# A change to a kernel

A Trainium2 kernel in raw Bass. Each change is traced through the code before it is run; then its result is given, and at the end why.

## The inputs

From the reference program:

~~~python
D_MODEL = 1024
BATCH = 1
SEQ = 1024
DEPTH = 1
CHUNK = 64
N_LEFT_CHUNKS = 8
LEFT = N_LEFT_CHUNKS * CHUNK
BAND = (N_LEFT_CHUNKS + 1) * CHUNK
ATTN_HEADS = 8
HEAD_DIM = 64
D_ATTN = ATTN_HEADS * HEAD_DIM
MAX_REL = 256
N_REL = 2 * MAX_REL + 1
D_CONV = D_MODEL - D_ATTN
CONV_WIDTH = 31
N_BRANCHES = 2
D_IN = 2 * D_CONV + 3 * D_ATTN + N_BRANCHES * D_MODEL
N_EXPERTS = 16
N_GROUPS = 4
EXPERTS_PER_GROUP = N_EXPERTS // N_GROUPS
TOP_K = 2
D_FF_EXPERT = 512
ALPHA = (2.0 * DEPTH) ** 0.25
BETA = (8.0 * DEPTH) ** -0.25
LN_EPS = 1e-5
kernel_name = "hybrid_conv_chunkattn_grouped_moe_deepnorm"
_drawn_inputs = setup_inputs
def setup_inputs(seed: int = 0) -> dict:
    key = jax.random.key(seed)
    ks = jax.random.split(key, 24)
    L, D = DEPTH, D_MODEL
    nrm = lambda k, shape, s: jax.random.normal(k, shape, jnp.float32) * s
    return {
        "x": nrm(ks[0], (BATCH, SEQ, D), 1.0),
        "w_in": nrm(ks[1], (L, D, D_IN), D ** -0.5),
        "b_in": nrm(ks[2], (L, D_IN), 0.02),
        "w_dw": nrm(ks[3], (L, CONV_WIDTH, D_CONV), CONV_WIDTH ** -0.5),
        "b_dw": nrm(ks[4], (L, D_CONV), 0.02),
        "ln_conv_g": 1.0 + nrm(ks[5], (L, D_CONV), 0.02),
        "ln_conv_b": nrm(ks[6], (L, D_CONV), 0.02),
        "w_conv_out": nrm(ks[7], (L, D_CONV, D), D_CONV ** -0.5),
        "rel_bias": nrm(ks[8], (L, ATTN_HEADS, N_REL), 0.1),
        "w_attn_out": nrm(ks[9], (L, D_ATTN, D), D_ATTN ** -0.5),
        "w_o": nrm(ks[10], (L, D, D), BETA * D ** -0.5),
        "b_o": nrm(ks[11], (L, D), 0.02),
        "ln1_g": 1.0 + nrm(ks[12], (L, D), 0.02),
        "ln1_b": nrm(ks[13], (L, D), 0.02),
        "w_router": nrm(ks[14], (D, N_EXPERTS), D ** -0.5),
        "b_router": nrm(ks[15], (N_EXPERTS,), 0.01),
        "w_gate_up": nrm(ks[16], (L, N_EXPERTS, D, 2 * D_FF_EXPERT), D ** -0.5),
        "w_down": nrm(ks[17], (L, N_EXPERTS, D_FF_EXPERT, D), BETA * D_FF_EXPERT ** -0.5),
        "ln2_g": 1.0 + nrm(ks[18], (L, D), 0.02),
        "ln2_b": nrm(ks[19], (L, D), 0.02),
    }
def setup_inputs(seed=0):
    import zlib
    import numpy as np
    out = dict(_drawn_inputs(seed))
    spreads = {}
    factors = {'b_in': 3.246,
     'b_dw': 3.32,
     'ln_conv_g': 4.58,
     'ln_conv_b': 8.0,
     'rel_bias': 5.346,
     'ln2_g': 8.47,
     'ln2_b': 8.262,
     'b_router': 3.111}
    for name, (base, spread) in spreads.items():
        noise = np.random.default_rng([zlib.crc32(name.encode()), seed]).standard_normal(out[name].shape)
        drawn = base * np.exp(spread * noise) if base else spread * noise
        out[name] = __import__('jax').numpy.asarray(drawn.astype(out[name].dtype))
    for name, factor in factors.items():
        out[name] = (out[name] * factor).astype(out[name].dtype)
    return out
~~~

## The kernel

This version passes the check below. Parts that the changes do not touch are left out, as marked.

~~~python
import numpy as np
import concourse.bass as bass
from concourse import mybir
from contextlib import ExitStack
F32 = mybir.dt.float32
F32R = mybir.dt.float32r
I32 = mybir.dt.int32
U32 = mybir.dt.uint32
ALU = mybir.AluOpType
ACT = mybir.ActivationFunctionType
AX = mybir.AxisListType
P = 128
D = 1024
SEQ = 1024
KC = D // P
TT = SEQ // P
HALF = 512
DC = 512
CB = DC // P
# ... lines 20 to 24 left out
BANDW = BANDT * P
SCALE = HD ** -0.5
NE, NGRP, EPG = 16, 4, 4
FF = 512
FC = FF // P
MAX_TILES = NE + (2 * SEQ - 1) // P
TAB = 32
WROWS = KC + FC
ALPHA = 2.0 ** 0.25
EPS = 1e-5
MASKED = -1e30
RING, RAWS = 4, 2
# ... lines 37 to 42 left out
def block_columns():
# ... lines 44 to 51 left out
        cols += [gc + j, ga + j, o + j]
    cols += [wo + j for j in range(KC)]
# ... lines 54 to 66 stand in the diff
    c[:, C_EARLIER:C_EARLIER + 16] = np.tril(np.ones((4, 4)), -1).ravel()
    return c
# ... lines 69 to 75 stand in the diff
        arena = ctx.enter_context(nc.sbuf_tensor("arena", [P, ARENA], mybir.dt.uint8))
        base = nc.sbuf_base - ARENA
        KB = 1024
        def at(name, shape, dt, kb):
            size = int(np.prod(shape[1:])) * 4
            assert kb * KB + size <= ARENA, name
            return nc.alloc_sbuf_tensor_at(name, shape, dt, offset=base + int(kb * KB))
# ... lines 83 to 96 left out
        bias = at("bias", [P, 2, BANDW], F32, 184.5)
# ... lines 98 to 100 left out
        tapped = at("tapped", [P, SEQ], F32, 116)
# ... lines 102 to 116 left out
        x1 = at("x1", [P, TT, D], F32, 170)
        bo_b = at("bo_b", [P, D], F32, 152.5)
        g1_b = at("g1_b", [P, D], F32, 156.5)
        b1_b = at("b1_b", [P, D], F32, 160.5)
        wh2 = at("wh2", [P, 4, KC, P], F32R, 120)
        wl2 = at("wl2", [P, 4, KC, P], F32R, 136)
        x1t = at("x1t", [P, KC, P], F32, 164.5)
        cst = at("cst", [P, C_REST], F32, 152.5)
# ... lines 125 to 131 stand in the diff
        gu_l = at("gu_l", [P, 2, KC, 1024], F32R, 64)
        gu_raw = at("gu_raw", [P, 2, KC, 1024], F32, 64)
        dn_h = at("dn_h", [P, FC, 1024], F32R, 128)
        dn_l = at("dn_l", [P, FC, 1024], F32R, 144)
        dn_raw = at("dn_raw", [P, FC, 1024], F32, 160)
        xg = at("xg", [P, D], F32, 176)
        xgh = at("xgh", [P, D], F32R, 180)
        xgl = at("xgl", [P, D], F32R, 184)
        hb = at("hb", [P, FF], F32, 188)
        hbh = at("hbh", [P, FF], F32R, 190)
# ... lines 142 to 152 stand in the diff
            t = at(name, shape, dt, small)
            small += -(-int(np.prod(shape[1:])) * 4 // 32) * 32 / KB
            return t
        b_in_t = tiny("b_in_t", [P, 36])
# ... lines 157 to 162 stand in the diff
        rinv = tiny("rinv", [P, 2])
        st6 = tiny("st6", [P, 2, 6])
        mv = tiny("mv", [P, TT, 2])
# ... lines 166 to 174 stand in the diff
        rows_i = tiny("rows_i", [P, NE], I32)
        br_b = tiny("br_b", [P, NE])
        ident_t = tiny("ident_t", [P, P])
        ident = ident_t[:]
        ps = ctx.enter_context(nc.psum_tensor("ps", [P, 8, HALF], F32))
        psf = ps[:, :, :].rearrange("p b n -> p (b n)")
        def sem(name):
            return ctx.enter_context(nc.semaphore(name))
        x_in = [sem(f"x_in{k}") for k in range(KC)]
        par_in = sem("par_in")
        raw_in = [sem(f"raw_in{r}") for r in range(RAWS)]
# ... lines 186 to 205 left out
        xres_in = [sem(f"xres_in{i}") for i in range(TT)]
        lnp_in = sem("lnp_in"); xres_ok = sem("xres_ok"); tap_p = sem("tap_p"); zero_ok = sem("zero_ok"); zero_out = sem("zero_out")
# ... lines 208 to 214 stand in the diff
            s, r = divmod(n - N_GLU, N_SEG)
            if 0 <= s < 2 and r < 2:
                eng.wait_ge(v_done, TT * (s + 1))
            elif n >= FIRST_WO:
                eng.wait_ge(wo_done, TT)
            else:
                eng.wait_ge(blk_used, blk(n))
# ... lines 222 to 231 left out
        with nc.Block() as block:
            @block.sync
            def _(sp):
# ... lines 235 to 248 left out
                sp.dma_start(ident, consts[:, C_ID:C_ID + P]).then_inc(par_in, 16)
# ... lines 250 to 253 left out
                after = {N_GLU + 6: 1, N_GLU + N_SEG + 4: 2, FIRST_OUT: 3}
                for n in range(RAWS, FIRST_WO + 4 + RAWS):
# ... lines 256 to 265 stand in the diff
                for t in range(TT):
                    if t == 3:
                        sp.wait_ge(m_lo, KC)
                    sp.dma_start(x1[:, t, :], x[P * t:P * t + P, :]).then_inc(xres_in[t], 16)
                for n in range(FIRST_WO + 4 + RAWS, N_BLOCKS):
                    load_block(n)
                sp.wait_ge(xres_ok, TT)
                sp.dma_start(cst[:], consts[:, C_TRI:C_WIDTH]).then_inc(wr_in, 16)
                sp.dma_start(wr_t[:], w_r).then_inc(wr_in, 16)
                sp.dma_start(br_b[:], b_r.partition_broadcast(P)).then_inc(wr_in, 16)
                sp.wait_ge(wo_done, TT)
                moe_parts["load_expert_0"](sp)
# ... lines 278 to 288 stand in the diff
                    hi, lo = (wh2[:, own], wl2[:, own]) if own >= 0 else (wh[:, n % RING], wl[:, n % RING])
                    pool.wait_ge(raw_in[n % RAWS], 16 * (n // RAWS + 1))
# ... lines 291 to 294 left out
                    pool.tensor_scalar(hi, raw[:, n % RAWS], 1.0, 1.0, ALU.mult, ALU.mult).then_inc(w_hi, 1)
                    pool.wait_ge(w_hi, n + 1)
                    pool.tensor_tensor(lo, raw[:, n % RAWS], hi, ALU.subtract).then_inc(w_lo, 1)
                def conv_taps(j, k0, k1):
                    pool.wait_ge(u_ready, j + 1)
                    for k in range(k0, k1):
                        tap, w = u[:, j, k:k + SEQ], dw_t[:, j, k:k + 1]
                        if k == 0:
                            pool.tensor_scalar(cv[:, j, :], tap, w, cpar[:, 0, j:j + 1], ALU.mult, ALU.add).then_inc(conv_p, 1)
                        else:
                            if k > 1:
                                pool.wait_ge(conv_p, k)
                            pool.tensor_scalar(tapped[:], tap, w, 1.0, ALU.mult, ALU.mult).then_inc(tap_p, 1)
                            pool.wait_ge(tap_p, k)
                            pool.wait_ge(conv_p, k)
                            pool.tensor_tensor(cv[:, j, :], cv[:, j, :], tapped[:], ALU.add).then_inc(conv_p, 1)
# ... lines 311 to 317 stand in the diff
                    split_block(N_GLU + 5 + 2 * i)
                for n in range(N_GLU + 10, FIRST_WO + 4):
# ... lines 320 to 324 left out
            def _(pe):
# ... lines 326 to 329 left out
                def weights_left(n, bank):
                    pe.wait_ge(w_lo, n + 1)
                    s = n % RING
                    for k in range(KC):
                        if n == 0:
                            pe.wait_ge(x_lo, k + 1)
                        for h in range(2):
                            c = slice(HALF * h, HALF * h + HALF)
                            last = mm3(ps[:, bank + h, :], wh[:, s, k], wl[:, s, k], xh[:, k, c], xl[:, k, c],
                                       k == 0, k == KC - 1)
                    return last
                for j in range(CB):
                    if j >= 2:
                        pe.wait_ge(u_ready, j - 1)
                    bank = 4 * (j % 2)
                    weights_left(2 * j, bank).then_inc(blk_used, 1)
                    weights_left(2 * j + 1, bank + 2).then_inc(blk_used, 1)
                def project_v(s):
# ... lines 348 to 350 left out
                    for t in range(TT):
# ... lines 352 to 359 left out
                        for k in range(KC):
                            last = mm3(ps[:, 4 + t % 4, 0:2 * P], xh[:, k, c], xl[:, k, c],
                                       wh[:, r:r + 2, k, :], wl[:, r:r + 2, k, :], k == 0, k == KC - 1)
                        last.then_inc(v_done, 1)
                def project_qk(b):
# ... lines 365 to 367 left out
                    for i in range(2):
                        pe.wait_ge(w_lo, n + i + 1)
                        r = (n + i) % RING
                        for h in range(2):
                            c = slice(HALF * h, HALF * h + HALF)
                            for k in range(KC):
                                last = mm3(ps[:, 2 * i + h, :], wh[:, r, k], wl[:, r, k], xh[:, k, c], xl[:, k, c],
                                           k == 0, k == KC - 1)
                            last.then_inc(blk_used if h else qk_half, 1)
                def scores(n, h):
# ... lines 378 to 383 left out
                    for k0 in range(0, nt * P, HALF):
                        w = min(HALF, nt * P - k0)
                        kk = slice(P * kt + k0, P * kt + k0 + w)
                        last = mm3(ps[:, 2 * h + k0 // HALF, 0:w], qh[r, q], ql[r, q], kh[r, kk], kl[r, kk], True, True)
# ... lines 388 to 498 left out
            def _(act):
# ... lines 500 to 586 left out
                for j in range(CB + 1):
                    if j < CB:
# ... lines 589 to 591 left out
                        act.activation(act_u[j % 2][:], cv[:, j, :], ACT.Silu, scale=cpar[:, 1, j:j + 1],
                                       bias=cpar[:, 2, j:j + 1]).then_inc(silu_done, 1)
# ... lines 594 to 609 left out
                for j in range(KC):
                    src = mixa if j < 4 else mixb
                    act.activation(mh[:, j, :], src[:, j % 4, :], ACT.Copy).then_inc(m_hi, 1)
                for t in range(TT + 1):
                    if t < TT:
                        act.wait_ge(st_ok, t + 1)
                        act.activation(rstd[:, t:t + 1], mv[:, t, 1:2], ACT.Sqrt, bias=eps[:]).then_inc(sd_ok, 1)
# ... lines 617 to 619 left out
            @block.vector
            def _(dve):
# ... lines 622 to 628 stand in the diff
                    a = 4 * (j % 2)
                    dve.scalar_tensor_tensor(out=u[:, j, PAD:], in0=psf[:, HALF * a:HALF * a + SEQ],
                                             scalar=b_in_t[:, j:j + 1], in1=sig[:, j % 2, :],
                                             op0=ALU.add, op1=ALU.mult).then_inc(u_ready, 1)
                def conv_taps(j, k0, k1):
                    dve.wait_ge(u_ready, j + 1)
                    for k in range(k0, k1):
                        tap, w = u[:, j, k:k + SEQ], dw_t[:, j, k:k + 1]
                        if k == 0:
                            dve.tensor_scalar(cv[:, j, :], tap, w, cpar[:, 0, j:j + 1], ALU.mult, ALU.add).then_inc(conv_d, 1)
# ... lines 639 to 671 left out
                def transposed_lo(n):
                    for j in range(chunks(n % TT)):
                        bank, cols, w = chunk(n, j)
# ... lines 675 to 777 left out
                for g in range(2):
                    for t in range(TT):
# ... lines 780 to 783 left out
                        dve.wait_ge(wo_done, i + 1)
                        if g == 0:
                            dve.wait_ge(xres_ok, t + 1)
                        dve.tensor_tensor(x1[:, t, c], x1[:, t, c], ps[:, i % 4, :], ALU.add).then_inc(wo_add, 1)
                        if g:
                            dve.wait_ge(wo_add, i + 1)
                            finish_row(t)
                moe_parts["vector"](dve)
# ... lines 792 to 824 stand in the diff
    by_te = lambda a: a.rearrange("p (t e) -> p t e", e=NE)
    by_g = lambda a: a.rearrange("p (g e) -> p g e", e=EPG)
    prob, t1, both, rk, pick0, pick1, pos, tot = (rt[:, i, :] for i in range(8))
    picks = (pick0, pick1)
    s8 = rt[:, 8, :].rearrange("p (i n) -> p i n", n=16)
    s32 = rt[:, 9, :].rearrange("p (i n) -> p i n", n=32)
    def load(eng, row, i):
        return eng.value_load(tab[0:1, row, bass.ds(i, 1)], min_val=0, max_val=NE - 1 if row == T_E else 1)
    def ends(eng):
        total = eng.value_load(cum_i[0:1, NE - 1:NE], min_val=NE, max_val=MAX_TILES)
        end2 = eng.value_load(ends_i[0:1, 0:1], min_val=NE - 2, max_val=MAX_TILES - 2)
        end1 = eng.value_load(ends_i[0:1, 1:2], min_val=NE - 1, max_val=MAX_TILES - 1)
        return total, end2, end1
    def when(eng, row, i, static, then):
        if static is not None:
            if static:
                then()
            return
        flag = load(eng, row, i)
        with eng.If(flag > 0):
            then()
        eng.nop()
    def split_gu(i):
        return True if isinstance(i, int) and i == 0 else None
    def split_dn(i):
        return {0: False, 1: True}.get(i) if isinstance(i, int) else None
    def load_gu(sp, e, par, rows_before=None):
        for j in range(4):
# ... lines 853 to 856 left out
            sp.dma_start(gu_raw[:, par, 2 * j:2 * j + 2, :], wexp[e][:, 2 * j:2 * j + 2, :]).then_inc(gu_in[j], 16)
    def load_dn(sp, e):
        sp.dma_start(dn_raw[:], wexp[e][:, KC:WROWS, :]).then_inc(dn_in, 16)
    def sync_part(sp):
        sp.wait_ge(wo_done, 2 * TT)
        load_gu(sp, 1, 1)
        sp.wait_ge(lg_done, TT)
        sp.wait_ge(x1_out, 16 * TT)
        load_dn(sp, 0)
        sp.wait_ge(ids_done, 2)
        sp.wait_ge(tables, 1)
        for e in range(1, NE):
# ... lines 869 to 894 stand in the diff
            pool.wait_ge(idc, i + 1)
            pool.sem_inc(id_set, 1)
# ... lines 897 to 909 stand in the diff
        step(1, False)
        step(2)
        with pool.Fori(3, MAX_TILES) as i:
# ... lines 913 to 929 stand in the diff
                pool.wait_ge(f_ln, t + 1)
                pool.tensor_tensor(xf[:, t, :], xf[:, t, :], g2_b[:], ALU.mult).then_inc(f_gp, 1)
                pool.wait_ge(f_gp, POOL_G.index(t) + 1)
            else:
                pool.wait_ge(f_g, t + 1 - sum(r < t for r in POOL_G))
            pool.tensor_tensor(xf[:, t, :], xf[:, t, :], b2_b[:], ALU.add).then_inc(f_ok, 1)
    def transpose_x1(pe, t):
        pe.wait_ge(x1_ok, t + 1)
        if t:
            pe.wait_ge(xt_rc, t)
        for k in range(KC):
            last = pe.transpose(psf[:, 4 * HALF + P * k:4 * HALF + P * k + P], x1[:, t, P * k:P * k + P], ident)
        last.then_inc(xt_r, 1)
    def logits(pe, t):
# ... lines 944 to 946 left out
        for k in range(KC):
            last = pe.matmul(ps[:, 6, NE * t:NE * t + NE], x1t[:, k, :], wr_t[:, k, :], start=k == 0, stop=k == KC - 1)
        last.then_inc(lg_done, 1)
# ... lines 950 to 953 left out
    def tensor_part(pe):
        pe.wait_ge(m_ready, 1)
        pe.matmul(ps[:, 3, 0:P], tri, both, start=True, stop=True)
        pe.matmul(ps[:, 4, 0:P], ones[:], both, start=True, stop=True).then_inc(pos_done, 1)
# ... lines 958 to 964 stand in the diff
        total, end2, end1 = ends(pe)
        def transpose_x(i):
            pe.wait_ge(gath, i * 16 + 16)
            if not (isinstance(i, int) and i == 0):
                pe.wait_ge(tx_lo, i)
            for k in range(KC):
                last = pe.transpose(psf[:, P * k:P * k + P], xg[:, P * k:P * k + P], ident)
            last.then_inc(tx_done, 1)
        def up(i):
# ... lines 974 to 980 stand in the diff
                               gu_h[:, bass.ds(par, 1), k, c], gu_l[:, bass.ds(par, 1), k, c], k == 0, k == KC - 1)
                if k % 2:
                    last.then_inc(gu_rows, 1)
        def transpose_h(i):
# ... lines 985 to 987 left out
            for k in range(FC):
                last = pe.transpose(ps[:, 4, P * k:P * k + P], hb[:, P * k:P * k + P], ident)
            last.then_inc(th_done, 1)
# ... lines 991 to 997 stand in the diff
                for h in range(2):
                    c = slice(HALF * h, HALF * h + HALF)
                    last = mm3(pe, ps[:, 6 + h, :], hbh[:, P * k:P * k + P], hbl[:, P * k:P * k + P],
                               dn_h[:, k, c], dn_l[:, k, c], k == 0, k == FC - 1)
            last.then_inc(dn_done, 1)
# ... lines 1003 to 1017 left out
            pe.nop()
# ... lines 1019 to 1035 stand in the diff
            act.wait_ge(lg_done, t)
        act.activation(x1t[:, :, :].rearrange("p k c -> p (k c)"), psf[:, 4 * HALF:6 * HALF], ACT.Copy).then_inc(xt_rc, 1)
    def scalar_part(act):
        act.wait_ge(r_exp_in, 1)
        act.activation(prob, prob, ACT.Exp).then_inc(r_exp, 1)
        def gu_high(e, par, rows):
            for k in rows:
                act.wait_ge(gu_in[k // 2], e * 16 + 16)
                act.activation(gu_h[:, par, k, :], gu_raw[:, par, k, :], ACT.Copy).then_inc(gu_hi, 1)
        act.wait_ge(wo_done, 2 * TT)
# ... lines 1046 to 1048 left out
        total, end2, end1 = ends(act)
# ... lines 1050 to 1054 left out
        def down_rows(i, first=False, before=None):
            e = 0 if first else load(act, T_E, i - 1)
            act.wait_ge(dn_in, e * 16 + 16)
            if not first:
                act.wait_ge(dn_done, i - 1 if before is None else before)
            for k in range(FC):
                act.activation(dn_h[:, k, :], dn_raw[:, k, :], ACT.Copy).then_inc(dn_hi, 1)
# ... lines 1062 to 1066 left out
        def gate_rows(i, rows):
            e, par = load(act, T_E, i), load(act, T_NEXT, i)
            gu_high(e + 1, bass.ds(par, 1), rows)
# ... lines 1070 to 1074 left out
        def step(i):
            first = isinstance(i, int) and i == 0
# ... lines 1077 to 1085 left out
        with act.Fori(3, MAX_TILES) as i:
            with act.If(i < total):
                step(i)
# ... lines 1089 to 1101 stand in the diff
    def vector_part(dve):
        count = [0]
        V = nc.vector
        def link(ins):
            count[0] += 1
            ins.then_inc(rchain, 1)
            dve.wait_ge(rchain, count[0])
        def over(a, n, m):
            return a.unsqueeze(2).broadcast_to([P, n, m])
# ... lines 1111 to 1125 left out
        top = s8[:, 0, 0:TT]
# ... lines 1127 to 1133 left out
        link(V.scalar_tensor_tensor(out=t1, in0=rk, scalar=1.5, in1=p, op0=ALU.is_lt, op1=ALU.mult))
        gs, gr = s32[:, 0, :], s32[:, 1, :]
        link(V.reduce_sum(gs, by_g(t1), AX.X))
        rank(gr, gs, 8, big[:, 0:128], big[:, 128:256])
        link(V.tensor_scalar(gr, gr, 0.5, None, ALU.is_lt))
        for c, pick in enumerate(picks):
# ... lines 1140 to 1145 stand in the diff
        n_e, nt, cum, base = (s8[:, i, :] for i in range(1, 5))
        link(V.reduce_sum(n_e, tot_et, AX.X))
        cmp7 = big[:, 0:NE * 7].rearrange("p (e k) -> p e k", k=7)
        link(V.tensor_tensor(cmp7, over(n_e, NE, 7), thr.unsqueeze(1).broadcast_to([P, NE, 7]), ALU.is_gt))
# ... lines 1150 to 1160 left out
        for c, pick in enumerate(picks):
            hi, lo, q = s8[:, 5, 0:TT], s8[:, 6, 0:TT], s8[:, 7, 0:TT]
            link(V.tensor_tensor(t1, pick, pos, ALU.mult))
            link(V.reduce_sum(lo, by_te(t1), AX.X))
            link(V.tensor_tensor(by_te(t1), by_te(pick), base.unsqueeze(1).broadcast_to([P, TT, NE]), ALU.mult))
            link(V.reduce_sum(hi, by_te(t1), AX.X))
            c8 = big[:, 0:TT * 7].rearrange("p (t k) -> p t k", k=7)
            link(V.tensor_tensor(c8, over(lo, TT, 7), thr.unsqueeze(1).broadcast_to([P, TT, 7]), ALU.is_ge))
# ... lines 1169 to 1178 stand in the diff
        et, fst, fl = s32[:, 0, :], s32[:, 1, :], s32[:, 2, :]
        ie = big[:, 0:TAB * NE].rearrange("p (i e) -> p i e", e=NE)
        link(V.tensor_tensor(ie, over(iota[:, 0:TAB], TAB, NE), cum.unsqueeze(1).broadcast_to([P, TAB, NE]), ALU.is_ge))
        link(V.reduce_sum(et, ie, AX.X))
# ... lines 1183 to 1189 left out
        link(V.tensor_copy(tab[:, T_SPLIT_DN, 1:TAB], fst[:, 0:TAB - 1]))
        link(V.scalar_tensor_tensor(out=tab[:, T_SPLIT_GU, :], in0=et, scalar=NE - 1.5, in1=fst, op0=ALU.is_lt, op1=ALU.mult))
        link(V.tensor_scalar(rows_i[:], cum, -1.0, 4.0, ALU.add, ALU.mult))
        link(V.tensor_scalar(ends_i[:, 0:1], cum[:, NE - 1:NE], -2.0, None, ALU.add))
# ... lines 1194 to 1206 stand in the diff
            dve.wait_ge(tx_hi, i + 1)
# ... lines 1208 to 1230 stand in the diff
            when(dve, T_SPLIT_DN, i, split_dn(i), lambda: down_rows(i, static and i == 1))
            if not (static and i < 2):
# ... lines 1233 to 1239 stand in the diff
        with dve.Fori(3, MAX_TILES) as i:
            with dve.If(i < total):
                step(i)
            dve.nop()
        when(dve, T_SPLIT_DN, total, None, lambda: down_rows(total))
# ... lines 1245 to 1257 stand in the diff
            dve.bn_aggr(mv[:, t, :], st6[:]).then_inc(f_mv, 1)
        def normalise(t):
            dve.wait_ge(f_sd, t + 1)
            dve.reciprocal(rstd[:, t:t + 1], rstd[:, t:t + 1]).then_inc(f_rs, 1)
            dve.wait_ge(f_rs, t + 1)
            dve.scalar_tensor_tensor(out=nmr[:, t:t + 1], in0=mv[:, t, 0:1], scalar=-1.0, in1=rstd[:, t:t + 1],
                                     op0=ALU.mult, op1=ALU.mult).then_inc(f_nm, 1)
        def scale_row(t):
            dve.wait_ge(f_ln, t + 1)
            dve.tensor_tensor(xf[:, t, :], xf[:, t, :], g2_b[:], ALU.mult).then_inc(f_g, 1)
# ... lines 1268 to 1274 stand in the diff
                scale_row(t - 2)
        dve.wait_ge(f_g, TT - len(POOL_G))
        dve.wait_ge(f_ok, TT - 1)
        dve.tensor_tensor(xf[:, TT - 1, :], xf[:, TT - 1, :], b2_b[:], ALU.add).then_inc(f_ok, 1)
# ... lines 1279 to 1281 left out
def laid_out(x, w_in, b_in, w_dw, b_dw, ln_conv_g, ln_conv_b, w_conv_out, rel_bias, w_attn_out, w_o, b_o,
# ... lines 1283 to 1290 left out
    wexp = np.concatenate([np.asarray(w_gate_up)[0].reshape(NE, KC, P, 2 * FF), np.asarray(w_down)[0].reshape(NE, FC, P, D)], 1)
# ... lines 1292 to 1312 left out
~~~

## The check

Each version is built for the chip and then run in the instruction-level simulator with its race detector on. The run must end, and the outputs must be finite and agree with the reference within bounds. A version can fail by a data race, a semaphore race, a deadlock, NaN or inf, wrong values, a read of memory that it has not written, or a refusal by the build. The simulator fills memory that was never written with NaN and refuses most reads of bytes that still belong to an earlier tile.

## Change 1, to the kernel above

~~~diff
--- before.py
+++ after.py
@@ -54,13 +54,15 @@
     return cols
 C_ID, C_TRI, C_IOTA, C_TOK, C_THR, C_UPTO, C_BEFORE, C_EARLIER = 0, 128, 256, 384, 392, 400, 656, 720
 C_WIDTH = 736
+C_SPARE = C_THR + 7
 C_REST = C_WIDTH - C_TRI
 def constants():
     c = np.zeros((P, C_WIDTH), np.float32)
     c[:, C_ID:C_ID + P] = np.eye(P)
     c[:, C_TRI:C_TRI + P] = np.triu(np.ones((P, P)), 1)
     c[:, C_IOTA:C_IOTA + P] = np.arange(P)[None, :]
-    c[:, C_TOK:C_TOK + TT] = np.arange(P)[:, None] + P * np.arange(TT)[None, :]
+    c[:, C_TOK:C_TOK + TT] = 1 + np.arange(P)[:, None] + P * np.arange(TT)[None, :]
+    c[:, C_SPARE] = 1 + SEQ + np.arange(P)
     c[:, C_THR:C_THR + 7] = P * np.arange(1, 8)[None, :]
     c[:, C_UPTO:C_UPTO + NE * NE] = np.tril(np.ones((NE, NE))).ravel()
     c[:, C_BEFORE:C_BEFORE + TT * TT] = np.tril(np.ones((TT, TT)), -1).ravel()
@@ -69,7 +71,7 @@
 def encoder_layer(nc, xT, x, wblk, b_in, dw, dwb, lncg, lncb, relb, b_o, ln1_g, ln1_b,
                   w_r, b_r, wexp, ln2_g, ln2_b, consts, out):
     x1_dram = nc.dram_tensor("x1_rows", (SEQ, D), F32, kind="Internal").ap()
-    y_dram = nc.dram_tensor("y_slots", (MAX_TILES * P, D), F32, kind="Internal").ap()
+    acc_dram = nc.dram_tensor("acc_rows", (SEQ + P, D), F32, kind="Internal").ap()
     ctx = ExitStack()
     with ctx:
         ARENA = 207 * 1024 + 512
@@ -125,7 +127,7 @@
         wr_t = at("wr_t", [P, KC, NE], F32, 155)
         ones = at("ones", [P, P], F32, 155.5)
         hot_a = at("hot_a", [P, 2, TT, P], F32, 128)
-        hot_b = at("hot_b", [P, 2, TT, TAB], F32, 136)
+        hot_b = at("hot_b", [P, 2, TT, 2, TAB], F32, 147)
         rt = at("rt", [P, 10, P], F32, 138)
         big = at("big", [P, TT * NE * TT], F32, 143)
         gu_h = at("gu_h", [P, 2, KC, 1024], F32R, 0)
@@ -142,11 +144,8 @@
         hbl = at("hbl", [P, FF], F32R, 192)
         ys = at("ys", [P, D], F32, 194)
         xf = at("xf", [P, TT, D], F32, 0)
-        y1 = at("y1", [P, TT, D], F32, 32)
-        y2 = at("y2", [P, TT, D], F32, 64)
         g2_b = at("g2_b", [P, D], F32, 96)
         b2_b = at("b2_b", [P, D], F32, 100)
-        diag = at("diag", [P, 2, TT, P], F32, 104)
         small = 204.5
         def tiny(name, shape, dt=F32):
             nonlocal small
@@ -157,6 +156,7 @@
         cpar = tiny("cpar", [P, 3, CB])
         dw_t = tiny("dw_t", [P, CB, CW])
         eps = tiny("eps", [P, 1])
+        eps2 = tiny("eps2", [P, 1])
         mx = tiny("mx", [P, 2])
         nmx = tiny("nmx", [P, 2])
         rs = tiny("rs", [P, 2])
@@ -166,9 +166,11 @@
         rstd = tiny("rstd", [P, TT])
         nmr = tiny("nmr", [P, TT])
         wgt = tiny("wgt", [P, 2, TT])
-        slot_i = tiny("slot_i", [P, 2, TT], I32)
         ids_i = tiny("ids_i", [P, TAB], I32)
         id_now = tiny("id_now", [P, 1], I32)
+        to_i = tiny("to_i", [P, TAB], I32)
+        to_now = tiny("to_now", [P, 1], I32)
+        w_slot = tiny("w_slot", [P, TAB])
         tab = tiny("tab", [P, 5, TAB], I32)
         cum_i = tiny("cum_i", [P, NE], I32)
         ends_i = tiny("ends_i", [P, 2], I32)
@@ -208,7 +210,7 @@
         wo_done = sem("wo_done"); wo_add = sem("wo_add")
         st_ok = sem("st_ok"); var_ok = sem("var_ok"); sd_ok = sem("sd_ok"); rst_ok = sem("rst_ok")
         ln_g = sem("ln_g"); x1_ok = sem("x1_ok")
-        x1_out = sem("x1_out"); wr_in = sem("wr_in")
+        x1_out = sem("x1_out"); acc_out = sem("acc_out"); wr_in = sem("wr_in")
         def blk(n):
             return n + 1 - sum(2 for s in range(2) if n > N_GLU + N_SEG * s)
         def wait_used(eng, n):
@@ -256,10 +258,9 @@
                     load_block(n)
                     if n in after:
                         load_bias(after[n])
-                    for i in range(NE + 2 * (n - RAWS), min(NE + 2 * (n - RAWS) + 2, MAX_TILES)):
-                        if i == NE:
-                            sp.wait_ge(zero_ok, 1)
-                        sp.dma_start(y_dram[P * i:P * i + P, :], tapped[:]).then_inc(zero_out, 16)
+                    if n == RAWS:
+                        sp.wait_ge(zero_ok, 1)
+                        sp.dma_start(acc_dram[SEQ:SEQ + P, :], tapped[:]).then_inc(zero_out, 16)
                 sp.wait_ge(blk_used, blk(FIRST_WO - 1))
                 for dst, src in ((bo_b, b_o), (g1_b, ln1_g), (b1_b, ln1_b)):
                     sp.dma_start(dst[:], src.partition_broadcast(P)).then_inc(lnp_in, 16)
@@ -278,11 +279,13 @@
                 for t in range(TT):
                     sp.wait_ge(x1_ok, t + 1)
                     sp.dma_start(x1_dram[P * t:P * t + P, :], x1[:, t, :]).then_inc(x1_out, 16)
+                    sp.dma_start(acc_dram[P * t:P * t + P, :], x1[:, t, :]).then_inc(acc_out, 16)
                 moe_parts["sync"](sp)
             @block.gpsimd
             def _(pool):
                 pool.memset(tapped[:], 0.0).then_inc(zero_ok, 1)
                 pool.memset(eps[:], EPS).then_inc(init_p, 1)
+                pool.memset(eps2[:], EPS / ALPHA ** 2).then_inc(init_p, 1)
                 pool.memset(u[:, :, 0:PAD], 0.0).then_inc(init_p, 1)
                 def split_block(n):
                     own = n - FIRST_WO - RING
@@ -311,7 +314,7 @@
                 for n in range(N_GLU + 4):
                     split_block(n)
                 pool.wait_ge(par_in, 96)
-                pool.wait_ge(zero_out, 16 * (MAX_TILES - NE))
+                pool.wait_ge(zero_out, 16)
                 for i in range(3):
                     conv_taps(CB - 1, 10 * i, min(10 * i + 10 + i // 2, CW))
                     split_block(N_GLU + 4 + 2 * i)
@@ -622,7 +625,7 @@
                 for k in range(KC):
                     dve.wait_ge(x_hi, k + 1)
                     dve.tensor_tensor(xl[:, k, :], xraw[:, k, :], xh[:, k, :], ALU.subtract).then_inc(x_lo, 1)
-                dve.wait_ge(init_p, 2)
+                dve.wait_ge(init_p, 3)
                 dve.wait_ge(par_in, 96)
                 def glu(j):
                     dve.wait_ge(sig_ready, j + 1)
@@ -792,33 +795,34 @@
     return nc
 T_E, T_PAR, T_NEXT, T_SPLIT_DN, T_SPLIT_GU = range(5)
 POOL_G = (1, 3, 5)
+POOL_GU, POOL_DN = (2, 5, 7), (1, 3)
 def moe(nc, sem, m):
     (x1, x1t, hot_a, hot_b, wr_t, ones, rt, big, gu_h, gu_l, gu_raw, dn_h, dn_l, dn_raw, xg, xgh, xgl, hb, hbh, hbl, ys,
-     xf, y1, y2, diag, g2_b, b2_b, cst, eps, st6, mv, rstd, nmr, wgt, slot_i, ids_i, id_now, tab, cum_i, ends_i, rows_i, br_b,
+     xf, g2_b, b2_b, cst, eps2, st6, mv, rstd, nmr, wgt, ids_i, id_now, to_i, to_now, w_slot, tab, cum_i, ends_i, rows_i, br_b,
      ps, psf, ident) = (m[k] for k in (
          "x1 x1t hot_a hot_b wr_t ones rt big gu_h gu_l gu_raw dn_h dn_l dn_raw xg xgh xgl hb hbh hbl ys "
-         "xf y1 y2 diag g2_b b2_b cst eps st6 mv rstd nmr wgt slot_i ids_i id_now tab cum_i ends_i rows_i br_b "
+         "xf g2_b b2_b cst eps2 st6 mv rstd nmr wgt ids_i id_now to_i to_now w_slot tab cum_i ends_i rows_i br_b "
          "ps psf ident").split())
-    wexp, ln2_g, ln2_b, out, x1_dram, y_dram = (m[k] for k in "wexp ln2_g ln2_b out x1_dram y_dram".split())
-    wr_in, wo_done, x1_ok, x1_out, xres_ok = (m[k] for k in "wr_in wo_done x1_ok x1_out xres_ok".split())
+    wexp, ln2_g, ln2_b, out, x1_dram, acc_dram = (m[k] for k in "wexp ln2_g ln2_b out x1_dram acc_dram".split())
+    wr_in, wo_done, x1_ok, x1_out, acc_out, xres_ok = (m[k] for k in "wr_in wo_done x1_ok x1_out acc_out xres_ok".split())
     gu_in = [sem(f"gu_in{j}") for j in range(4)]; dn_in = sem("dn_in")
-    gu_hi = sem("gu_hi"); gu_lo = sem("gu_lo")
-    dn_hi = sem("dn_hi"); dn_lo = sem("dn_lo")
+    gu_hi = sem("gu_hi"); gu_lo_d = sem("gu_lo_d"); gu_lo_p = sem("gu_lo_p")
+    dn_hi = sem("dn_hi"); dn_lo_d = sem("dn_lo_d"); dn_lo_p = sem("dn_lo_p")
     xt_r = sem("xt_r"); xt_rc = sem("xt_rc"); lg_done = sem("lg_done")
     rchain = sem("rchain"); r_exp = sem("r_exp"); r_exp_in = sem("r_exp_in")
     m_ready = sem("m_ready"); pos_done = sem("pos_done"); hot = sem("hot"); ids_done = sem("ids_done")
     tables = sem("tables"); ids_ok = sem("ids_ok")
-    idc = sem("idc"); id_set = sem("id_set"); gath = sem("gath")
+    idc = sem("idc"); toc = sem("toc"); slots_ok = sem("slots_ok"); id_set = sem("id_set"); gath = sem("gath")
     tx_done = sem("tx_done"); tx_hi = sem("tx_hi"); tx_lo = sem("tx_lo"); gu_rows = sem("gu_rows")
     silu_ok = sem("silu_ok"); h_ok = sem("h_ok")
     th_done = sem("th_done"); th_hi = sem("th_hi"); th_lo = sem("th_lo"); dn_done = sem("dn_done")
     y_ok = sem("y_ok"); y_out = sem("y_out")
-    ln2_in = sem("ln2_in"); xf_in = [sem(f"xf_in{i}") for i in range(TT)]; y_in = [sem(f"y_in{i}") for i in range(TT)]
-    f_diag = sem("f_diag"); f_sum = sem("f_sum"); f_gp = sem("f_gp"); f_b = sem("f_b"); f_st = sem("f_st"); f_mv = sem("f_mv"); f_sd = sem("f_sd")
+    ln2_in = sem("ln2_in"); xf_in = [sem(f"xf_in{i}") for i in range(TT)]
+    f_gp = sem("f_gp"); f_st = sem("f_st"); f_mv = sem("f_mv"); f_sd = sem("f_sd")
     f_rs = sem("f_rs"); f_nm = sem("f_nm"); f_ln = sem("f_ln"); f_g = sem("f_g"); f_ok = sem("f_ok"); f_out = sem("f_out")
     def const(c, n):
         return cst[:, c - C_TRI:c - C_TRI + n]
-    tri, iota, tok, thr = const(C_TRI, P), const(C_IOTA, P), const(C_TOK, TT), const(C_THR, 7)
+    tri, iota, tok, thr, spare = const(C_TRI, P), const(C_IOTA, P), const(C_TOK, TT), const(C_THR, 7), const(C_SPARE, 1)
     upto = const(C_UPTO, NE * NE).rearrange("p (a b) -> p a b", b=NE)
     before = const(C_BEFORE, TT * TT).rearrange("p (a b) -> p a b", b=TT)
     earlier = const(C_EARLIER, 16).rearrange("p (a b) -> p a b", b=4)
@@ -869,26 +873,34 @@
             if e + 1 < NE:
                 load_gu(sp, e + 1, (e + 1) % 2,
                         sp.value_load(rows_i[0:1, e - 1:e], min_val=0, max_val=4 * MAX_TILES - 4))
-            sp.wait_ge(dn_lo, FC * e)
+            sp.wait_ge(dn_lo_d, 2 * e)
+            sp.wait_ge(dn_lo_p, 2 * e)
             load_dn(sp, e)
         total = sp.value_load(cum_i[0:1, NE - 1:NE], min_val=NE, max_val=MAX_TILES)
         sp.wait_ge(gu_rows, 4 * total)
         sp.dma_start(g2_b[:], ln2_g.partition_broadcast(P)).then_inc(ln2_in, 16)
         sp.dma_start(b2_b[:], ln2_b.partition_broadcast(P)).then_inc(ln2_in, 16)
+        sp.wait_ge(y_out, total * 16)
         for t in range(TT):
-            sp.dma_start(xf[:, t, :], x1_dram[P * t:P * t + P, :]).then_inc(xf_in[t], 16)
+            sp.dma_start(xf[:, t, :], acc_dram[P * t:P * t + P, :]).then_inc(xf_in[t], 16)
         for t in range(TT):
             sp.wait_ge(f_ok, t + 1)
             sp.dma_start(out[P * t:P * t + P, :], xf[:, t, :]).then_inc(f_out, 16)
         sp.wait_ge(f_out, 16 * TT)
-    def gu_low(eng, e, par):
+    def dn_low(eng, e, rows, done):
+        for k in rows:
+            eng.wait_ge(dn_hi, e * 4 + (k + 1))
+            eng.tensor_tensor(dn_l[:, k, :], dn_raw[:, k, :], dn_h[:, k, :], ALU.subtract).then_inc(done, 1)
+    def gu_low(eng, e, par, rows, done):
+        for k in rows:
+            eng.wait_ge(gu_hi, e * 8 + (k + 1))
+            eng.tensor_tensor(gu_l[:, par, k, :], gu_raw[:, par, k, :], gu_h[:, par, k, :], ALU.subtract).then_inc(done, 1)
+    def pool_part(pool):
         for k in range(KC):
-            eng.wait_ge(gu_hi, e * KC + (k + 1))
-            eng.tensor_tensor(gu_l[:, par, k, :], gu_raw[:, par, k, :], gu_h[:, par, k, :], ALU.subtract).then_inc(gu_lo, 1)
-    def pool_part(pool):
-        gu_low(pool, 0, 0)
+            gu_low(pool, 0, 0, (k,), gu_lo_p if k in POOL_GU else gu_lo_d)
         pool.wait_ge(ids_ok, 1)
         pool.wait_ge(x1_out, 16 * TT)
+        pool.wait_ge(acc_out, 16 * TT)
         pool.wait_ge(xt_r, TT)
         def gather(i):
             pool.tensor_copy(id_now[:], ids_i[:, i:i + 1] if isinstance(i, int) else ids_i[:, bass.ds(i, 1)]).then_inc(idc, 1)
@@ -897,13 +909,26 @@
             pool.indirect_dma_start(out=xg[:], out_offset=None, in_=x1_dram,
                                     in_offset=bass.IndirectOffsetOnAxis(ap=id_now[:, 0:1], axis=0)).then_inc(gath, 16)
         def store(i):
+            pool.tensor_copy(to_now[:], to_i[:, i:i + 1] if isinstance(i, int) else to_i[:, bass.ds(i, 1)]).then_inc(toc, 1)
+            pool.wait_ge(toc, i + 1)
             pool.wait_ge(y_ok, i + 1)
-            pool.dma_start(y_dram[bass.ds(i * P, P), :], ys[:]).then_inc(y_out, 16)
+            pool.indirect_dma_start(out=acc_dram, out_offset=bass.IndirectOffsetOnAxis(ap=to_now[:, 0:1], axis=0),
+                                    in_=ys[:], in_offset=None, compute_op=ALU.add).then_inc(y_out, 16)
+        def down_rows(i, first=False):
+            e = 0 if first else load(pool, T_E, i - 1)
+            dn_low(pool, e, POOL_DN, dn_lo_p)
+        def gate_rows(i, rows, first=False):
+            e, par = (0, 1) if first else (load(pool, T_E, i), load(pool, T_NEXT, i))
+            gu_low(pool, e + 1, par if first else bass.ds(par, 1), rows, gu_lo_p)
         def step(i, has_store=True):
             pool.wait_ge(tx_done, i + 1)
             gather(i + 1)
+            first = isinstance(i, int) and i == 0
+            when(pool, T_SPLIT_DN, i, split_dn(i), lambda: down_rows(i, isinstance(i, int) and i == 1))
             if has_store:
                 store(i - 2)
+            when(pool, T_SPLIT_GU, i, split_gu(i), lambda: gate_rows(i, POOL_GU, first))
+        pool.wait_ge(slots_ok, 1)
         gather(0)
         total, end2, end1 = ends(pool)
         step(0, False)
@@ -913,17 +938,13 @@
             with pool.If(i < total):
                 step(i)
             pool.nop()
+        when(pool, T_SPLIT_DN, total, None, lambda: down_rows(total))
         store(end2)
         store(end1)
         pool.wait_ge(y_out, end1 * 16 + 16)
         pool.sem_inc(id_set, 1)
         pool.wait_ge(gath, total * 16 + 16)
         pool.sem_inc(id_set, 1)
-        for t in range(TT):
-            for c, y in enumerate((y1, y2)):
-                pool.indirect_dma_start(out=y[:, t, :], out_offset=None, in_=y_dram,
-                                        in_offset=bass.IndirectOffsetOnAxis(ap=slot_i[:, c, t:t + 1], axis=0)
-                                        ).then_inc(y_in[t], 16)
         pool.wait_ge(ln2_in, 32)
         for t in range(TT - 1):
             if t in POOL_G:
@@ -958,7 +979,7 @@
         for c in range(2):
             pe.wait_ge(hot, c + 1)
             for t in range(TT):
-                last = pe.matmul(ps[:, 5, 0:TAB], hot_a[:, c, t, :], hot_b[:, c, t, :], start=c == 0 and t == 0,
+                last = pe.matmul(ps[:, 5, 0:2 * TAB], hot_a[:, c, t, :], hot_b[:, c, t].rearrange("p a i -> p (a i)"), start=c == 0 and t == 0,
                                  stop=c == 1 and t == TT - 1)
             last.then_inc(ids_done, 1)
         pe.wait_ge(tables, 1)
@@ -974,7 +995,10 @@
             e, par = load(pe, T_E, i), load(pe, T_PAR, i)
             pe.wait_ge(tx_lo, i + 1)
             for k in range(KC):
-                pe.wait_ge(gu_lo, e * KC + (k + 1))
+                if k in POOL_GU:
+                    pe.wait_ge(gu_lo_p, e * len(POOL_GU) + (POOL_GU.index(k) + 1))
+                else:
+                    pe.wait_ge(gu_lo_d, e * (KC - len(POOL_GU)) + (k - sum(r < k for r in POOL_GU) + 1))
                 for h in range(2):
                     c = slice(HALF * h, HALF * h + HALF)
                     last = mm3(pe, ps[:, 2 + h, :], xgh[:, P * k:P * k + P], xgl[:, P * k:P * k + P],
@@ -991,7 +1015,8 @@
         def down(i):
             e = load(pe, T_E, i)
             pe.wait_ge(th_lo, i + 1)
-            pe.wait_ge(dn_lo, e * FC + FC)
+            pe.wait_ge(dn_lo_d, e * 2 + 2)
+            pe.wait_ge(dn_lo_p, e * 2 + 2)
             if not (isinstance(i, int) and i == 0):
                 pe.wait_ge(y_ok, i)
             for k in range(FC):
@@ -1019,17 +1044,6 @@
         down(end2)
         transpose_h(end1)
         down(end1)
-        pe.wait_ge(y_ok, end1 + 1)
-        for t in range(TT):
-            pe.wait_ge(f_diag, 2 * t + 2)
-            pe.wait_ge(y_in[t], 32)
-            if t >= 4:
-                pe.wait_ge(f_b, t - 3)
-            for h in range(2):
-                for c, y in enumerate((y1, y2)):
-                    last = pe.matmul(ps[:, 2 * (t % 4) + h, :], diag[:, c, t, :], y[:, t, HALF * h:HALF * h + HALF],
-                                     start=c == 0, stop=c == 1)
-            last.then_inc(f_sum, 1)
     def copy_x1t(act, t):
         act.wait_ge(xt_r, t + 1)
         if t:
@@ -1089,13 +1103,9 @@
             act.nop()
         when(act, T_SPLIT_DN, total, None, lambda: down_rows(total, before=end1))
         h_t(end1)
-        act.wait_ge(gu_rows, 4 * total)
-        for t in range(TT):
-            for c in range(2):
-                act.activation(diag[:, c, t, :], ident, ACT.Copy, scale=wgt[:, c, t:t + 1]).then_inc(f_diag, 1)
         for t in range(TT):
             act.wait_ge(f_mv, t + 1)
-            act.activation(rstd[:, t:t + 1], mv[:, t, 1:2], ACT.Sqrt, bias=eps[:]).then_inc(f_sd, 1)
+            act.activation(rstd[:, t:t + 1], mv[:, t, 1:2], ACT.Sqrt, bias=eps2[:]).then_inc(f_sd, 1)
             act.wait_ge(f_nm, t + 1)
             act.activation(xf[:, t, :], xf[:, t, :], ACT.Identity, scale=rstd[:, t:t + 1],
                            bias=nmr[:, t:t + 1]).then_inc(f_ln, 1)
@@ -1140,6 +1150,13 @@
             link(V.scalar_tensor_tensor(out=by_g(pick), in0=by_g(rk), scalar=float(c), in1=over(gr, 32, EPG),
                                         op0=ALU.is_equal, op1=ALU.mult))
         V.tensor_tensor(both, pick0, pick1, ALU.add).then_inc(m_ready, 1)
+        for c, pick in enumerate(picks):
+            link(V.tensor_tensor(t1, p, pick, ALU.mult))
+            link(V.reduce_sum(wgt[:, c, :], by_te(t1), AX.X))
+        link(V.tensor_tensor(top, wgt[:, 0, :], wgt[:, 1, :], ALU.add))
+        link(V.reciprocal(top, top))
+        link(V.scalar_tensor_tensor(out=wgt[:, :, :], in0=wgt[:, :, :], scalar=1.0 / ALPHA,
+                                    in1=top.unsqueeze(1).broadcast_to([P, 2, TT]), op0=ALU.mult, op1=ALU.mult))
         dve.wait_ge(pos_done, 1)
         link(V.tensor_copy(tot, ps[:, 4, 0:P]))
         tot_et = tot.rearrange("p (t e) -> p e t", e=NE)
@@ -1169,10 +1186,11 @@
             link(V.reduce_sum(q, c8, AX.X))
             link(V.tensor_tensor(hi, hi, q, ALU.add))
             link(V.scalar_tensor_tensor(out=lo, in0=q, scalar=-float(P), in1=lo, op0=ALU.mult, op1=ALU.add))
-            link(V.scalar_tensor_tensor(out=slot_i[:, c, :], in0=hi, scalar=float(P), in1=lo, op0=ALU.mult, op1=ALU.add))
-            link(V.tensor_tensor(hot_b[:, c], iota[:, 0:TAB].unsqueeze(1).broadcast_to([P, TT, TAB]), over(hi, TT, TAB),
+            mine, w_mine = hot_b[:, c, :, 0, :], hot_b[:, c, :, 1, :]
+            link(V.tensor_tensor(mine, iota[:, 0:TAB].unsqueeze(1).broadcast_to([P, TT, TAB]), over(hi, TT, TAB),
                                  ALU.is_equal))
-            link(V.tensor_tensor(hot_b[:, c], hot_b[:, c], over(tok, TT, TAB), ALU.mult))
+            link(V.tensor_tensor(w_mine, mine, over(wgt[:, c, :], TT, TAB), ALU.mult))
+            link(V.tensor_tensor(mine, mine, over(tok, TT, TAB), ALU.mult))
             V.tensor_tensor(hot_a[:, c], iota.unsqueeze(1).broadcast_to([P, TT, P]), over(lo, TT, P),
                             ALU.is_equal).then_inc(hot, 1)
             dve.wait_ge(hot, c + 1)
@@ -1194,13 +1212,12 @@
         link(V.tensor_scalar(ends_i[:, 1:2], cum[:, NE - 1:NE], -1.0, None, ALU.add))
         V.tensor_copy(cum_i[:], cum).then_inc(tables, 1)
         dve.wait_ge(ids_done, 2)
-        V.tensor_copy(ids_i[:], ps[:, 5, 0:TAB]).then_inc(ids_ok, 1)
-        for c, pick in enumerate(picks):
-            link(V.tensor_tensor(t1, p, pick, ALU.mult))
-            link(V.reduce_sum(wgt[:, c, :], by_te(t1), AX.X))
-        link(V.tensor_tensor(top, wgt[:, 0, :], wgt[:, 1, :], ALU.add))
-        link(V.reciprocal(top, top))
-        link(V.tensor_tensor(wgt[:, :, :], wgt[:, :, :], top.unsqueeze(1).broadcast_to([P, 2, TT]), ALU.mult))
+        V.tensor_scalar(ids_i[:], ps[:, 5, 0:TAB], -1.0, 0.0, ALU.add, ALU.max).then_inc(ids_ok, 1)
+        link(V.tensor_copy(w_slot[:], ps[:, 5, TAB:2 * TAB]))
+        link(V.tensor_scalar(et, ps[:, 5, 0:TAB], 0.5, spare, ALU.is_lt, ALU.mult))
+        V.scalar_tensor_tensor(out=to_i[:], in0=ps[:, 5, 0:TAB], scalar=-1.0, in1=et, op0=ALU.add, op1=ALU.add).then_inc(slots_ok, 1)
+        mine_gu = [k for k in range(KC) if k not in POOL_GU]
+        mine_dn = [k for k in range(FC) if k not in POOL_DN]
         dve.wait_ge(tables, 1)
         total, end2, end1 = ends(dve)
         def x_t(i):
@@ -1208,23 +1225,24 @@
             dve.tensor_tensor(xgl[:], psf[:, 0:SEQ], xgh[:], ALU.subtract).then_inc(tx_lo, 1)
         def down_rows(i, first=False):
             e = 0 if first else load(dve, T_E, i - 1)
-            for k in range(FC):
-                dve.wait_ge(dn_hi, e * FC + (k + 1))
-                dve.tensor_tensor(dn_l[:, k, :], dn_raw[:, k, :], dn_h[:, k, :], ALU.subtract).then_inc(dn_lo, 1)
+            dn_low(dve, e, mine_dn, dn_lo_d)
         def h_t(i):
             dve.wait_ge(th_hi, i + 1)
             dve.tensor_tensor(hbl[:], ps[:, 4, :], hbh[:], ALU.subtract).then_inc(th_lo, 1)
-        def gate_rows(i, first=False):
+        def gate_rows(i, rows, first=False):
             e, par = (0, 1) if first else (load(dve, T_E, i), load(dve, T_NEXT, i))
-            gu_low(dve, e + 1, par if first else bass.ds(par, 1))
+            gu_low(dve, e + 1, par if first else bass.ds(par, 1), rows, gu_lo_d)
         def gate(i):
             dve.wait_ge(silu_ok, i + 1)
             dve.tensor_tensor(hb[:], hb[:], ps[:, 3, :], ALU.mult).then_inc(h_ok, 1)
         def y(i):
             dve.wait_ge(dn_done, i + 1)
-            if not (isinstance(i, int) and i == 0):
+            if isinstance(i, int) and i == 0:
+                dve.wait_ge(slots_ok, 1)
+            else:
                 dve.wait_ge(y_out, i * 16)
-            dve.tensor_copy(ys[:], psf[:, 6 * HALF:8 * HALF]).then_inc(y_ok, 1)
+            w = w_slot[:, i:i + 1] if isinstance(i, int) else w_slot[:, bass.ds(i, 1)]
+            dve.tensor_scalar(ys[:], psf[:, 6 * HALF:8 * HALF], w, None, ALU.mult).then_inc(y_ok, 1)
         def step(i):
             static = isinstance(i, int)
             x_t(i)
@@ -1233,7 +1251,7 @@
                 y(i - 2)
             if not (static and i == 0):
                 h_t(i - 1)
-            when(dve, T_SPLIT_GU, i, split_gu(i), lambda: gate_rows(i, static and i == 0))
+            when(dve, T_SPLIT_GU, i, split_gu(i), lambda: gate_rows(i, mine_gu, static and i == 0))
             gate(i)
         for i in range(3):
             step(i)
@@ -1245,13 +1263,8 @@
         y(end2)
         h_t(end1)
         y(end1)
-        def combine(t):
+        def statistics(t):
             dve.wait_ge(xf_in[t], 16)
-            dve.wait_ge(f_sum, t + 1)
-            bank = 2 * (t % 4)
-            dve.scalar_tensor_tensor(out=xf[:, t, :], in0=xf[:, t, :], scalar=ALPHA,
-                                     in1=psf[:, HALF * bank:HALF * bank + D], op0=ALU.mult, op1=ALU.add).then_inc(f_b, 1)
-            dve.wait_ge(f_b, t + 1)
             for h in range(2):
                 dve.bn_stats(st6[:, h, :], xf[:, t, HALF * h:HALF * h + HALF]).then_inc(f_st, 1)
             dve.wait_ge(f_st, 2 * t + 2)
@@ -1268,7 +1281,7 @@
         dve.wait_ge(ln2_in, 32)
         for t in range(TT + 2):
             if t < TT:
-                combine(t)
+                statistics(t)
             if 1 <= t <= TT:
                 normalise(t - 1)
             if t >= 2 and t - 2 not in POOL_G:
~~~

### Trace

1. The diff, in its order:
- `C_SPARE = 399`; `C_TOK` gains 1; the spare column holds 1025+p.
- `y_dram` becomes `acc_dram`, 1152 rows.
- `hot_b` doubles and moves to 147 KiB. `y1`, `y2` and `diag` go.
- Tinies: `eps2`, `to_i`, `to_now` and `w_slot` arrive, `slot_i` goes.
- Semaphore `acc_out`; one zero DMA for rows 1024..1151; x1 rows also stored to `acc_dram`; `init_p` count 3.
- `gu_lo` and `dn_lo` are each split into `_d` and `_p`; Pool takes gate rows 2, 5, 7 and down rows 1, 3.
- `store` becomes an indirect accumulate through `to_now`; `toc` and `slots_ok` are new.
- PE: bank 5 grows to 64 columns; the combine matmuls go.
- DVE: weights computed earlier, slot tables, `ys` scaled, `statistics` instead of `combine`.

2. Does the tiny area fit? It starts at 204.5 KiB in an arena of 207.5 KiB, so 3072 bytes. In 32-byte steps the running sum is: `b_in_t` 160, `cpar` 224, `dw_t` 736, `eps` 768, `eps2` 800, `mx`, `nmx`, `rs` and `rinv` 928, `st6` 992, `mv` 1056, `rstd` and `nmr` 1120, `wgt` 1184, `ids_i` 1312, `id_now` 1344, `to_i` 1472, `to_now` 1504, `w_slot` 1632, `tab` 2272, `cum_i` 2336, `ends_i` 2368, `rows_i` 2432, `br_b` 2496, `ident_t` 3008. It fits with 64 bytes left.

3. Does the new `hot_b` place clash? 2·8·2·32·4 = 4096 bytes, so 147..151. `big` ends at 147 and `cst` starts at 152.5. `wl2` (136..152) is dead once DVE has passed `wo_done` 16. `dn_l` row 0 (144..148) and row 1 (148..152) overlap it. Pool writes row 1 only after `pool.wait_ge(slots_ok, 1)`, which DVE raises after `ids_done` 2; DVE writes row 0 later in its own order. Closed.

4. Are the slot values right? An occupied slot sums to token+1, an empty one to 0. `ids_i = max(v-1, 0)`. `et` is 0 when v≥1, else 1025+p, so `to_i` is the token or 1024+p, within 1152 rows. A tile holds one expert, so indices are unique inside one DMA. `et` lies in `rt` row 9, which `dn_h` later covers, but ACT's `dn_h` work follows gather 0, and that follows `slots_ok`. `spare` is `cst` column 271, between `thr` and `upto`.

5. Is the arithmetic the same? LN(α·x1+m) with eps equals LN(x1+m/α) with eps/α². `wgt` carries 1/α and `eps2` is `EPS / ALPHA ** 2`. `wgt` is made under `link` before `w_mine`, and `hot` follows those links. `scalar_tensor_tensor` for `to_i` has one PSUM input and one SBUF input, which is legal. The PE rhs `hot_b[:, c, t]` is a contiguous run of 64. Values hold.

6. Do the split semaphores count? For expert e, Pool raises `gu_lo_p` by 3 and DVE `gu_lo_d` by 5; for e=0 Pool raises both. PE waits k=7 at 3e+3 and k=6 at 5e+5. DVE's first increment (expert 1) follows `x_t(0)`, hence gather 0, hence Pool's expert-0 pass. `dn_lo_*` is 2 per expert and SP waits 2e on both. Closed.

7. Can Pool's extra work block? Take step 4: `down_rows` waits for ACT's `dn_hi`, which needs `dn_done` 3 (tiles 0..2). `down(2)` needs `y_ok` 2, and `y(1)` needs `store(0)`, issued in Pool step 2. Then `store(2)` waits for `y(2)`, which needs `store(1)` from step 3. No cycle appears in the printed order; PE's own step body is left out.

8. Are accumulates ordered among themselves? A token sits in two tiles. `store(i)` waits for `y_ok` i+1, and `y(i)` first waits for `y_out` i*16, so `store(i-1)` has landed. The initial rows are awaited by `acc_out` 128 and the spare rows by `zero_out` 16. SP reads `acc_dram` after `y_out` reaches total*16. Closed.

9. Is x1 free when SP reuses it? `acc_out` DMAs read `x1`. SP waits for only `x1_out` 128 before `load_dn(sp, 0)`, which writes 160..176, over x1 row-tiles 0 and part of 1 (170..178). No wait on `acc_out` stands on SP. The Trainium skill's DMA page says that when a later descriptor of one queue on one engine completes, an earlier one has finished reading; the x1_out DMA of t=7 follows the acc DMAs of t=0 and 1, both on 16 engines. So the chip has an order here, by queue and not by semaphore. Whether the detector grants it is not shown. A possible fault.

10. Is `to_now` free when it is rewritten? `store(i)` begins with `pool.tensor_copy(to_now[:], ...)`, then waits for `toc` and `y_ok`, and only then issues the DMA whose offsets are `to_now`. The `y_ok` wait would prove `store(i-1)` complete, but it stands after the copy.
At step 4, `store(2)` copies after `tx_done` 5. That needs `tx_lo` 4, raised by DVE's `x_t(3)`, ahead of `y(1)` in the same DVE step, so it proves nothing about `store(1)`.
At the end it is sharper: `store(end2)` issues its DMA and `store(end1)` at once runs `to_now` ← column end1. No `y_out` wait lies between.

11. Does engine order cover step 10? `id_now` has a completion chain: `gather(i+1)` follows `tx_done` i+1, which follows `gath` for i. `to_now` has none. The GPSIMD page of the Trainium skill warns that consecutive Pool instructions are not a barrier between the Q7 cores, while SWDGE descriptors come from a pair of them; other cores may overwrite their partitions of `to_now` while the pair still reads offsets. So program order on Pool does not close it. If the offset read is booked to the DMA until completion, the overlap is met on every run at `store(end1)`.

12. Remaining: `xf` at 0..32 is loaded after `gu_rows` 4*total. `y(0)` waits for `slots_ok`, and `w_slot` is written before it. The removed PE combine took `f_diag`, `f_sum`, `f_b` and `y_in` with it, and no printed wait on them remains.

13. Weighing: arithmetic, counts, space and progress hold. Two reuses lack a semaphore: `to_now` under an in-flight indirect DMA, and x1 under the `acc_out` DMAs. The x1 reuse comes first in time but has queue order behind it; the `to_now` rewrite has no completion order at all and occurs in every run. The forecast is a data race, with some chance that offsets count as read at issue and the queue order is accepted.

Verdict before the run: it fails with a data race (chance of passing: 42 in 100).

### Result

The version failed with a data race.

~~~text
RaceCondition: Single-core race (core 0)
WRITE(to_now_132) without proper synchronization with prior op READ(to_now_132) that updates y_out to 16, but this WRITE only waited on y_out >= 0.
Prior Instruction I-1435 :  PL DMACopy out=[dt.float32@acc_rows_set:[[1024, 1152], [1, 1024]]] in=[dt.float32@ys_111_set:[[1024, 128], [1, 1024]], dt.int32@to_now_132_set:[[1, 128], [1, 1]], R[Pool_last_index_1433]] queue=qPoolDynamic mode=Copy oob_is_err=True cce_op=AluOpType.add single_packet=False ant_dge_precooked=False  update:S[y_out]+=16
Current Instruction I-1577 :  PL TensorCopy out=[dt.int32@to_now_132_set:[[1, 128], [1, 1]]] in=[dt.int32@to_i_131_set:R[Pool_tmp_1582][[32, 128], [1, 1]]]  update:S[toc]++1
~~~

## Trying a fix

Step 10 found it. The prior DMACopy that takes `y_out` to 16 is `store(0)`; the TensorCopy with a register-held column is `store(1)`, rewriting `to_now` behind no `y_out` wait. A repair needs that wait before the copy. Step 9's missing `acc_out` wait and `st6`, which lost its `f_b` wait, are mended too.

~~~diff
--- before.py
+++ after.py
@@ -867,4 +867,5 @@
         sp.wait_ge(lg_done, TT)
         sp.wait_ge(x1_out, 16 * TT)
+        sp.wait_ge(acc_out, 16 * TT)
         load_dn(sp, 0)
         sp.wait_ge(ids_done, 2)
@@ -910,4 +911,6 @@
                                     in_offset=bass.IndirectOffsetOnAxis(ap=id_now[:, 0:1], axis=0)).then_inc(gath, 16)
         def store(i):
+            if not (isinstance(i, int) and i == 0):
+                pool.wait_ge(y_out, i * 16)
             pool.tensor_copy(to_now[:], to_i[:, i:i + 1] if isinstance(i, int) else to_i[:, bass.ds(i, 1)]).then_inc(toc, 1)
             pool.wait_ge(toc, i + 1)
@@ -1266,4 +1269,6 @@
         def statistics(t):
             dve.wait_ge(xf_in[t], 16)
+            if t:
+                dve.wait_ge(f_mv, t)
             for h in range(2):
                 dve.bn_stats(st6[:, h, :], xf[:, t, HALF * h:HALF * h + HALF]).then_inc(f_st, 1)
~~~

`store(i)` now starts after the full count of the i earlier stores, so their offset reads are over. `y(i)` already waits for the same count, and those stores are issued earlier on Pool, so no cycle arises. The `acc_out` and `f_mv` waits count increments issued before them, which adds no cycle either. The first failure came at the second store, so later loop steps and the final normalisation are untried and may hide another fault. Chance of passing: 83 in 100.

The patched version passed the check.

The pass confirms that the `y_out` wait ends the reported race and that nothing hidden behind it fails; it was not run on a chip. The patch cures the fault. It gives up a small overlap: the `to_now` copy no longer runs under the preceding store. The `acc_out` wait adds more order than the check asked for, and holds back `load_dn(sp, 0)`. No run tested it or the `f_mv` wait alone. No further printed place needs mending.

## Why change 1 failed

The rule is that a tile of offsets stays in use by its indirect DMA until that DMA's completion count, so the next write must be ordered after that count. The message supplies it. Before the change, `store` was a plain DMA with its address in `bass.ds(i * P, P)` and had no such tile.

A chip is exposed, most plainly at `store(end1)`, whose copy directly follows `store(end2)`'s DMA. The Trainium skill's GPSIMD page says a core starts the next instruction once its own share is done, so other cores may overwrite offsets that the descriptor pair still reads. In the loop, `gather`'s `idc` wait lies between and may drain the pair.

The trace in hindsight. Step 10 decided it: the `y_ok` wait "stands after the copy", and `tx_done` proves nothing about the preceding store. It and step 11 illustrate the race at `store(2)` and `store(end1)`; the reported pair is the earlier `store(0)` against `store(1)`, by the same reasoning with `tx_done` 4 and `tx_lo` 3. The message settles step 11's condition.

Step 13 counts two reuses without a semaphore, and that count is short. Step 12 notes that `f_b` is gone but not that its wait in `combine(t)` stood between `bn_aggr` of row t-1 and the `bn_stats` of row t. In `statistics(1)` only `xf_in[1]` was left there. Whether the checker would have reported this pair is not shown.

Step 9's doubt about `x1` is answered by the failing run itself. Pool's down rows in `step(1)` wait for `dn_hi`, which ACT raises only after `dn_in` 16, so `load_dn(sp, 0)` had finished before the reported copy, with no race reported on `x1`. The checker thus accepted that reuse; for the chip the skill's finished-reading rule is the support. The patched version adds the `acc_out` wait all the same.

Step 4 rested on left-out ACT lines for when `dn_h` is first written, and step 7 on PE's left-out step body.

To carry over. When a plain DMA becomes an indirect one with its offsets in a reused tile, check that the next write of those bytes is ordered after the completion of the DMA that read them, for instance by its own wait or through a chain of waits as for `id_now`, and that what orders it stands before the write.
